# A change to a kernel

A Trainium2 kernel in Tile. Each change is traced through the code before it is run; then its result is given, and at the end why.

## The inputs

From the reference program:

~~~python
D_MODEL = 1024
BATCH = 1
SEQ = 1024
DEPTH = 1
DEC_BATCH = 8
DEC_SEQ = 1
PAST_LEN = 2048
PAGE_SIZE = 128
N_HEADS = 8
D_NOPE = 64
D_ROPE = 32
D_V = 64
Q_RANK = 384
KV_RANK = 256
ROPE_THETA = 10000.0
SM_SCALE = (D_NOPE + D_ROPE) ** -0.5
Q_BLOCK = 128
D_POOL = 512
POOL_WINDOWS = (2, 4, 8, 16)
N_POOL_GROUPS = len(POOL_WINDOWS)
POOL_GROUP = D_POOL // N_POOL_GROUPS
POOL_OUT_GROUP = D_MODEL // N_POOL_GROUPS
POOL_STATE = max(POOL_WINDOWS) - 1
D_FF = ((8 * D_MODEL // 3 + 255) // 256) * 256
IN_COLS = Q_RANK + KV_RANK + D_ROPE + D_POOL + 2 * D_MODEL
EPS = 1e-6
kernel_name = "mla_pool_parallel_gated_adaln_step"
_drawn_inputs = setup_inputs
def setup_inputs(seed: int = 0) -> dict:
    key = jax.random.key(seed)
    ks = iter(jax.random.split(key, 40))
    f32 = jnp.float32
    def nrm(shape, scale):
        return jax.random.normal(next(ks), shape, f32) * scale
    def gain(n):
        return 1.0 + 0.05 * jax.random.normal(next(ks), (DEPTH, n), f32)
    n_pages = PAST_LEN // PAGE_SIZE
    n_phys = (5 * DEC_BATCH * n_pages) // 4
    perm = jax.random.permutation(next(ks), n_phys)[: DEC_BATCH * n_pages]
    page_table = perm.reshape(DEC_BATCH, n_pages).astype(jnp.int32)
    return {
        "x_prompt": nrm((BATCH, SEQ, D_MODEL), 1.0),
        "x_sample": nrm((DEC_BATCH, DEC_SEQ, D_MODEL), 1.0),
        "cache_kv_latent": nrm((DEPTH, n_phys, PAGE_SIZE, KV_RANK), 1.0),
        "cache_k_rope": nrm((DEPTH, n_phys, PAGE_SIZE, D_ROPE), 1.0),
        "state_pool": nrm((DEPTH, DEC_BATCH, POOL_STATE, D_POOL), 1.0),
        "page_table": page_table,
        "c_prompt": nrm((BATCH, D_MODEL), 1.0),
        "c_sample": nrm((DEC_BATCH, D_MODEL), 1.0),
        "w_ada": nrm((DEPTH, D_MODEL, 6 * D_MODEL), D_MODEL ** -0.5),
        "b_ada": nrm((DEPTH, 6 * D_MODEL), 0.02),
        "g_norm1": gain(D_MODEL),
        "w_in": nrm((DEPTH, D_MODEL, IN_COLS), D_MODEL ** -0.5),
        "g_q_lat": gain(Q_RANK),
        "w_uq": nrm((DEPTH, Q_RANK, N_HEADS, D_NOPE + D_ROPE), Q_RANK ** -0.5),
        "g_kv_lat": gain(KV_RANK),
        "g_q_nope": gain(D_NOPE),
        "g_q_rope": gain(D_ROPE),
        "g_k_nope": gain(D_NOPE),
        "g_k_rope": gain(D_ROPE),
        "w_uk": nrm((DEPTH, KV_RANK, N_HEADS, D_NOPE), KV_RANK ** -0.5),
        "w_uv": nrm((DEPTH, KV_RANK, N_HEADS, D_V), KV_RANK ** -0.5),
        "w_attn_o": nrm((DEPTH, N_HEADS, D_V, D_MODEL), (N_HEADS * D_V) ** -0.5),
        "w_pool": nrm((DEPTH, N_POOL_GROUPS, POOL_GROUP, POOL_OUT_GROUP), POOL_GROUP ** -0.5),
        "s_pool": gain(D_MODEL),
        "w_out": nrm((DEPTH, D_MODEL, D_MODEL), D_MODEL ** -0.5),
        "g_norm2": gain(D_MODEL),
        "w_gu": nrm((DEPTH, D_MODEL, 2 * D_FF), D_MODEL ** -0.5),
        "w_down": nrm((DEPTH, D_FF, D_MODEL), D_FF ** -0.5),
    }
def setup_inputs(seed=0):
    import zlib
    import numpy as np
    out = dict(_drawn_inputs(seed))
    spreads = {}
    factors = {'cache_kv_latent': 4.802,
     'cache_k_rope': 8.0,
     'g_q_lat': 8.0,
     'g_q_nope': 8.0,
     'g_q_rope': 8.0,
     'g_k_nope': 8.0,
     's_pool': 3.064}
    for name, (base, spread) in spreads.items():
        noise = np.random.default_rng([zlib.crc32(name.encode()), seed]).standard_normal(out[name].shape)
        drawn = base * np.exp(spread * noise) if base else spread * noise
        out[name] = __import__('jax').numpy.asarray(drawn.astype(out[name].dtype))
    for name, factor in factors.items():
        out[name] = (out[name] * factor).astype(out[name].dtype)
    return out
~~~

## The kernel

This version passes the check below. Parts that the changes do not touch are left out, as marked.

~~~python
import numpy as np
from contextlib import ExitStack
import concourse.bacc as bacc
import concourse.bass as bass
import concourse.tile as tile
from concourse import mybir
from concourse.bass_utils import run_bass_kernel_spmd
F32 = mybir.dt.float32
F32R = mybir.dt.float32r
I32 = mybir.dt.int32
AF = mybir.ActivationFunctionType
ALU = mybir.AluOpType
AX = mybir.AxisListType
PSUM = bass.MemoryType.PSUM
DRAM = bass.MemoryType.DRAM
P = 128
DM = 1024
S = 1024
NB = 8
T = S + NB
C3 = T // 3
NCH = 3
H = 8
DN = 64
DR = 32
DH = DN + DR
QR = 384
KR = 256
NNAT = QR + KR + DR
DP = 512
FF = 2816
NF = FF // P
# ... lines 33 to 35 left out
NPHYS = 5 * NB * NPG // 4
EPS = 1e-6
# ... lines 38 to 44 stand in the diff
APUMP = (1,)
BATCHES = (3, 3, 2)
MB = max(BATCHES)
HB = 2
WNB = 3
WADA = 5
# ... lines 51 to 63 left out
PGN, RN = 2, 3
def _mm3(nc, out, sh, sl, mh, ml, first, last):
# ... lines 66 to 71 stand in the diff
    def __enter__(self):
        self.saved, self.tc.cur_priority = self.tc.cur_priority, self.mark
    def __exit__(self, *exc):
        self.tc.cur_priority = self.saved
class _K:
    def __init__(self, tc, I, O):
        self.tc, self.nc, self.I, self.O = tc, tc.nc, I, O
        self.ada_late = None
    def hi(self, eng, dst, src):
        nc = self.nc
        if eng == "a":
            nc.scalar.activation(dst, src, AF.Copy)
        elif eng == "p":
            nc.gpsimd.tensor_scalar(dst, src, 1.0, 0.0, ALU.mult, ALU.add)
        else:
            nc.vector.tensor_copy(dst, src)
    def split(self, dh, dl, src, eng="a", leng="v"):
        self.hi(eng, dh, src)
        e = self.nc.vector if leng == "v" else self.nc.gpsimd
        e.tensor_tensor(dl, src, dh.bitcast(F32), op=ALU.subtract)
    def weights(self, pool, src, kt, width, tag, eng="a", bufs=2, hbufs=None):
        nc = self.nc
        raw = pool.tile([P, kt, width], F32, name=tag + "_raw", tag=tag + "_raw", bufs=bufs)
        nc.sync.dma_start(raw, src)
        wh = pool.tile([P, kt, width], F32R, name=tag + "_hi", tag=tag + "_hi", bufs=hbufs or bufs)
        wl = pool.tile([P, kt, width], F32R, name=tag + "_lo", tag=tag + "_lo", bufs=hbufs or bufs)
        self.split(wh, wl, raw, eng)
        return wh, wl
# ... lines 100 to 102 left out
    def gate_weights(self, src, head=None):
# ... lines 104 to 113 left out
        nc, I = self.nc, self.I
# ... lines 115 to 117 left out
        acc = psp.tile([P, 512], F32, name="ada_ps", tag=ptag)
        for kt in range(8):
# ... lines 120 to 125 left out
        nc, I = self.nc, self.I
        acc = psp.tile([P, 512], F32, name="ada1", tag="tp")
# ... lines 128 to 141 left out
        acc = acc[:, 2 * P:2 * P + 18].rearrange("p (n c) -> p n c", n=2)
# ... lines 143 to 150 left out
    def ada_sum(self, i, pool, acc, g, dst):
        nc = self.nc
        e = pool.tile([P, P], F32, name="ada_e", tag="ada_e", bufs=2)
        nc.scalar.activation(e, acc[:, 0:P], AF.Copy)
        nc.tensor.matmul(acc[:, P:P + 9], e, self.esel, start=True, stop=True)
        nc.vector.tensor_scalar(self.mod[:, i, :], acc[:, P:P + 9], self.bada[:, i:i + 1], None, ALU.add)
        if g is not None:
            nc.vector.tensor_scalar(dst, self.mod[:, i, :], 1.0, g, ALU.add, ALU.mult)
# ... lines 159 to 170 left out
        tc, nc, I, O = self.tc, self.nc, self.I, self.O
        with ExitStack() as ctx:
            const = ctx.enter_context(tc.tile_pool(name="const", bufs=1))
            dram = ctx.enter_context(tc.tile_pool(name="dram", bufs=1, space=DRAM))
# ... lines 175 to 182 left out
            self.eps = const.tile([P, 1], F32, name="eps")
            nc.vector.memset(self.eps, EPS)
            self.sT = const.tile([P, 8, 32], F32, name="sT")
# ... lines 186 to 189 left out
            self.a2 = const.tile([P, 8, 9], F32, name="a2")
            self.ones = const.tile([P, P], F32, name="ones")
# ... lines 192 to 212 left out
        tc, nc, I, O = self.tc, self.nc, self.I, self.O
        xs = [hp.tile([P, T], F32, name=f"x{kt}", tag=f"hl{kt}") for kt in range(8)]
# ... lines 215 to 226 left out
            with tc.tile_pool(name="xp", bufs=1) as xp:
# ... lines 228 to 236 left out
                        sq = xp.tile([P, T], F32, name="sq", bufs=2)
# ... lines 238 to 246 left out
                sp = self.ps.tile([P, 16], F32, name="n1", tag="mm")
# ... lines 248 to 275 left out
                    hl = hp.tile([P, T], F32R, name="hl", tag=f"hl{kt}")
# ... lines 277 to 309 left out
        return [self.ps.tile([P, 512], F32, name=n, tag="mm") for n in ("pa", "pb")]
    def latents(self, tt, pa, pb, kt):
        cols = slice(0, P) if tt == 8 else slice(NB + tt * P, NB + (tt + 1) * P)
        for w0, w1, acc in ((0, 384, pa[:, :384]), (384, 672, pb[:, :288])):
# ... lines 314 to 316 left out
        nc, I = self.nc, self.I
# ... lines 318 to 334 left out
        tc, nc, I, O = self.tc, self.nc, self.I, self.O
# ... lines 336 to 347 left out
            rs = sm.tile([P, 3], F32, name="rs")
# ... lines 349 to 429 left out
        for tt in range(2, 8):
# ... lines 431 to 439 left out
        for _ in range(n):
            if next(self.fill, None) is None:
                break
    def gate_pools(self, c):
        tc = self.tc
        self.wts.append(c.enter_context(tc.tile_pool(name="wtp1", bufs=1, side="right")))
        wt = c.enter_context(tc.tile_pool(name="wtp", bufs=2, side="right"))
        self.nraw = self.nproj = 0
        gp = c.enter_context(tc.tile_pool(name="gp", bufs=1, side="right"))
        ev = c.enter_context(tc.tile_pool(name="ev", bufs=1, side="right"))
        ps = c.enter_context(tc.tile_pool(name="psg", bufs=2, space=PSUM))
        return gp, wt, ev, ps
    def proj(self, wpool, ps, src, tag="wt", head=None):
        nc = self.nc
        with _Urgent(self.tc, self.mark):
            raw = self.gate_weights(src, head)
            wh, wl = (self.wts[self.nproj % 2].tile([P, 8, P], F32R, name=tag + n) for n in ("_hi", "_lo"))
            self.nproj += 1
            self.split(wh, wl, raw, "a", GWL)
        for i in range(NCH):
            cs = slice(i * C3, (i + 1) * C3)
            acc = ps.tile([P, 512], F32, name="pj", tag="pj")[:, :C3]
            for kt in range(8):
                _mm3(nc, acc, wh[:, kt], wl[:, kt], self.hh[kt][:, cs], self.hl[kt][:, cs], kt == 0, kt == 7)
            yield i, cs, acc
    def gates(self, gp, wt, ev, ps):
        tc, nc, I, O = self.tc, self.nc, self.I, self.O
        stT = gp.tile([P, 4, NB, 15], F32, name="stT")
        nc.sync.dma_start(stT, I["stT"])
# ... lines 469 to 475 stand in the diff
                a2 = 0 <= k < 8
                self.ada_unit(i, wt, ps, "pj", self.gvec[:, 1, k:k + 1] if a2 else None,
                              self.a2[:, k] if a2 else None)
                break
        def gate_a(j):
            for i, cs, acc in self.proj(wt, ps, I["win_t"][4 + j], head=HOLD[1 + j + j // 2]):
                sa = ev.tile([P, C3], F32, name="sb", bufs=3)
                nc.scalar.activation(sa, acc, AF.Tanh, scale=0.5)
                self.dma(self.sga_d[j][:, cs], sa)
                if ADA[1]:
                    ada()
                yield 1
        for g in range(4):
# ... lines 489 to 501 left out
            a, sh = up, 1
# ... lines 503 to 513 left out
            st = ev.tile([P, NB], F32, name="st")
# ... lines 515 to 526 left out
                    pb = ps.tile([P, 512], F32, name="pj", tag="pj")[:, :C3]
# ... lines 528 to 552 left out
    def attention(self):
        tc, nc, I, O = self.tc, self.nc, self.I, self.O
        with ExitStack() as c:
            wk = c.enter_context(tc.tile_pool(name="awk", bufs=2))
            sm = c.enter_context(tc.tile_pool(name="asm", bufs=4))
# ... lines 558 to 662 left out
        tc, nc, I = self.tc, self.nc, self.I
# ... lines 664 to 699 left out
        nc, I = self.nc, self.I
        ap, wk, sm, ps = self.ap, self.wk, self.sm, self.ps
# ... lines 702 to 711 left out
        raws = []
# ... lines 713 to 779 left out
        nc, I = self.nc, self.I
        wk, sm, ps, ap = self.wk, self.sm, self.ps, self.ap
# ... lines 782 to 805 left out
        nc, wk, ps = self.nc, self.wk, self.ps
# ... lines 807 to 813 left out
        c0, ck, cq = (264, 0, 256) if b % 2 else (256, H, 0)
# ... lines 815 to 838 left out
    def decode_batch(self, f, m, nr, ssq):
        nc, I = self.nc, self.I
        wk, sm, ps, ap = self.wk, self.sm, self.ps, self.ap
        self.ropes(0)
        ssq, nr = ssq[:, :m], nr[:, :, :m]
        nc.scalar.activation(ssq, ssq, AF.Sqrt, scale=1.0 / DN, bias=self.eps)
        nc.vector.reciprocal(ssq, ssq)
        S = ap.tile([P, MB, NPG + 1, H], F32, name="S")[:, :m]
# ... lines 847 to 855 left out
        tm = ps.tile([P, 512], F32, name="tm", tag="d")
# ... lines 857 to 866 left out
        nc.scalar.activation(p, S, AF.Exp, scale=SM)
        acc = self.psa.tile([P, 512], F32, name="dacc", tag="da")
        W = KR + 1
# ... lines 870 to 880 left out
        def last():
            for j in range(m):
                ls = sm.tile([1, W], F32, name="lats", bufs=1)
                nc.vector.memset(ls[:, KR:W], 1.0)
                nc.sync.dma_start(ls[:, 0:KR], self.lat_s_d[f + j:f + j + 1])
                nc.tensor.matmul(acc[32 * j:32 * j + 8, :W], p[0:1, j, NPG], ls, start=False,
                                 stop=True, tile_position=(0, 32 * j))
            tp = ps.tile([P, 512], F32, name="dtp", tag="d")
            tv = tp[:, :16 * m].rearrange("p (k j h) -> p k j h", k=2, j=m)
            for j in range(m):
                rr = sm.tile([NB, 1], F32, name="drr")
                nc.vector.reciprocal(rr, acc[32 * j:32 * j + 8, KR:W])
                ol = sm.tile([NB, KR], F32, name="dol")
                nc.vector.tensor_scalar(ol, acc[32 * j:32 * j + 8, :KR], rr, None, ALU.mult)
                for k in range(2):
                    nc.tensor.transpose(tv[:, k, j], ol[:, k * P:(k + 1) * P], self.ident[:NB, :NB])
            nc.vector.tensor_copy(self.oL[:, :, f:f + m, :], tv)
        return [(lambda t=t: rnd(t)) for t in range(NPG)] + [last]
    def decode_out(self):
        nc, I, ps, wk = self.nc, self.I, self.ps, self.wk
        wuv = self.pg.tile([P, 2, 512], F32, name="wuv", tag="pg", bufs=PGB)
        nc.sync.dma_start(wuv, I["w_uv"].rearrange("(k p) c -> p k c", p=P))
        o = ps.tile([P, 4, NB], F32, name="dout", tag="d")
        for h in range(H):
            r0 = (h % 2) * DN
            for k in range(2):
                nc.tensor.matmul(o[r0:r0 + DN, h // 2], wuv[:, k, h * DN:(h + 1) * DN], self.oL[:, k, :, h],
                                 start=(k == 0), stop=(k == 1), tile_position=(0, r0))
        os = self.sm.tile([P, 4, NB], F32, name="dos")
        nc.vector.tensor_copy(os, o)
        nc.sync.dma_start(self.o_d[:, :, 0:NB].rearrange("a p c -> p a c"), os)
# ... lines 912 to 935 stand in the diff
            def heads(k, i):
                ot = m(f"c1_{22 + i}" if k == 3 else f"c1_{16 + 2 * k + i}", "ot")
                nc.sync.dma_start(two(ot), seg(self.o_d[k], i))
                os[i][k] = [m(f"c0_{24 + 2 * i + n}" if k == 3 else f"c{i}_{2 * k + n}", "os", F32R) for n in range(2)]
# ... lines 940 to 979 stand in the diff
                gates_in(0, j)
            gt1, gt2 = self.mod[:, 16:24, :], self.mod[:, 40:48, :]
            sh2 = self.mod[:, 24:32, :]
            nc.vector.tensor_scalar(gt1, gt1, 0.5, None, ALU.mult)
# ... lines 984 to 991 stand in the diff
                      for j in range(8)]
# ... lines 993 to 1005 stand in the diff
                    xr = xw.tile([P, T2], F32, name="xr")
                    nc.sync.dma_start(two(xr), seg(I["xT"][j], i))
                    acc = ps.tile([P, 2, 512], F32, name="pj", tag="mm")[:, :, :HC]
                    for h in range(2):
                        cs = slice(h * HC, (h + 1) * HC)
# ... lines 1011 to 1017 stand in the diff
                        t = xw.tile([P, NB], F32, name="gas")
                        nc.vector.tensor_tensor(t, acc[:, 0, :NB], gt1[:, j, 0:8], op=ALU.mult)
                        nc.vector.tensor_tensor(x[:, :NB], t, xr[:, :NB], op=ALU.add)
# ... lines 1021 to 1222 stand in the diff
    pos = np.concatenate([np.arange(S), np.full(P, PAST)]).astype(f)
    ang = (pos[:, None] * inv[None, :]).astype(f)
    tab = np.concatenate([np.cos(ang), np.sin(ang)], 1).astype(f)
    ropet = np.ascontiguousarray(tab.reshape(9, P, DR).transpose(1, 0, 2))
# ... lines 1227 to 1229 left out
    for g, w in enumerate(WINDOWS):
# ... lines 1231 to 1234 left out
    return {"ropet": ropet, "icnt": icnt, "mask": mask, "esel": esel.reshape(P, 9), "ident": np.eye(P, dtype=f)}
def _coltiles(w):
    k, n = w.shape
    return w.reshape(k // P, P, n // P, P).transpose(2, 1, 0, 3)
def _layout(inp):
# ... lines 1240 to 1247 left out
    d = {
        "xT": x.T.reshape(8, P, T),
        "cT": cc.T.reshape(8, P, 9).transpose(1, 0, 2),
        "wada_t": _coltiles(a["w_ada"][0]),
# ... lines 1252 to 1254 left out
        "win_t": _coltiles(w_in[:, NNAT:]),
        "w_uq": a["w_uq"][0].reshape(QR, H * DH),
        "w_uk": a["w_uk"][0].reshape(KR, H * DN),
        "w_uv": a["w_uv"][0].reshape(KR, H * DN),
        "gains": np.broadcast_to(np.concatenate([a[n][0] for n in ("g_q_lat", "g_kv_lat", "g_q_nope", "g_q_rope",
                                                                   "g_k_nope", "g_k_rope")]), (P, 832)),
        "stT": a["state_pool"][0].transpose(2, 0, 1).reshape(4, P, NB, 15).transpose(1, 0, 2, 3),
        "wpool_t": a["w_pool"][0].reshape(4, P, 2, P).transpose(0, 2, 1, 3).reshape(8, P, 1, P),
# ... lines 1263 to 1269 stand in the diff
        "cnat": np.concatenate([lat, np.ones((NPHYS, PG, 1), np.float32)], 2),
    }
    d.update(_tables())
    return {k: np.ascontiguousarray(v) for k, v in d.items()}
_OUT = {
    "yT": [8, P, T],
# ... lines 1276 to 1282 left out
def _program(arrays):
    nc = bacc.Bacc("TRN2", target_bir_lowering=False, num_devices=1)
    I = {k: nc.dram_tensor(k, v.shape, mybir.dt.from_np(v.dtype), kind="ExternalInput").ap() for k, v in arrays.items()}
    O = {k: nc.dram_tensor("o_" + k, s, F32, kind="ExternalOutput").ap() for k, s in _OUT.items()}
# ... lines 1287 to 1303 left out
~~~

## The check

Each version is built for the chip and then run in the instruction-level simulator with its race detector on. The run must end, and the outputs must be finite and agree with the reference within bounds. A version can fail by a data race, a semaphore race, a deadlock, NaN or inf, wrong values, a read of memory that it has not written, or a refusal by the build. The simulator fills memory that was never written with NaN and refuses most reads of bytes that still belong to an earlier tile. Tile gives a tile its slot at its first write; tiles of one tag take their slots in the order in which the code first writes them, while other ready work may be reordered; a deadlock over slots is found when the kernel is built.

## Change 1, to the kernel above

~~~diff
--- before.py
+++ after.py
@@ -38,7 +38,6 @@
 SM = float(DH) ** -0.5
 WINDOWS = (2, 4, 8, 16)
 NEG = -1.0e30
-PARTS = (4, 4, 3)
 T2 = T // 2
 HC = T // 4
 PUMP = (0,)
@@ -66,6 +65,8 @@
     nc.tensor.matmul(out, sh, mh, start=first, stop=False)
     nc.tensor.matmul(out, sh, ml, start=False, stop=False)
     nc.tensor.matmul(out, sl, mh, start=False, stop=last)
+def two(ap):
+    return ap.rearrange("p (h n) -> p h n", h=2)
 class _Urgent:
     def __init__(self, tc, mark):
         self.tc, self.mark = tc, mark
@@ -469,7 +470,7 @@
         icnt = gp.tile([P, 4, 16], F32, name="icnt")
         nc.sync.dma_start(icnt, I["icnt"])
         spool = self.gvec[:, 2, :]
-        units = iter(range(16, 48))
+        units = iter(range(16, 40))
         def ada():
             for i in units:
                 k = i - 32
@@ -912,24 +913,21 @@
     def back(self, c):
         tc, nc, I, O = self.tc, self.nc, self.I, self.O
         M = c.enter_context(tc.tile_pool(name="M", bufs=1, side="right"))
-        W = c.enter_context(tc.tile_pool(name="W", bufs=1))
-        fw = c.enter_context(tc.tile_pool(name="fw", bufs=3))
-        sp = c.enter_context(tc.tile_pool(name="sp", bufs=1))
-        self.M, self.W, self.fw, self.sp = M, W, fw, sp
+        self.W = c.enter_context(tc.tile_pool(name="W", bufs=1))
+        fw = self.fw = c.enter_context(tc.tile_pool(name="fw", bufs=4))
+        self.sp = c.enter_context(tc.tile_pool(name="sp", bufs=1))
         self.x1_d = self.dram.tile([8, P, T], F32, name="x1_d")
-        self.act_d = self.dram.tile([NF, P, T], F32, name="act_d")
-        m = lambda tag, name, dt=F32: M.tile([P, T2], dt, name=name, tag=tag)
-        self.m = m
-        seg = lambda ap, i: ap.rearrange("p (h n) -> p h n", h=2)[:, :, i * HC:(i + 1) * HC]
-        self.seg = seg
-        two = lambda t: t.rearrange("p (h n) -> p h n", h=2)
+        self.cmb_d = self.dram.tile([7, NF // 2, P, 2, HC], F32, name="cmb_d")
+        self.ws_d = self.dram.tile([4, 4, P, NF // 2, P], F32, name="ws_d")
+        m = self.m = lambda tag, name, dt=F32: M.tile([P, T2], dt, name=name, tag=tag)
+        seg = self.seg = lambda ap, i: two(ap)[:, :, i * HC:(i + 1) * HC]
         with ExitStack() as r:
             pm = r.enter_context(tc.tile_pool(name="pm", bufs=2, space=PSUM))
             ps = r.enter_context(tc.tile_pool(name="psb", bufs=3, space=PSUM))
             xo = r.enter_context(tc.tile_pool(name="xo", bufs=1))
             xw = r.enter_context(tc.tile_pool(name="xw", bufs=2))
             os = [[None] * 4, [None] * 4]
-            six = [[m(f"c{i}_{8 + j}", "six") for j in range(8)] for i in range(2)]
+            six = [m(f"c1_{8 + j}", "six") for j in range(8)]
             wl = [[m(f"c1_{24 + 2 * n + q}", "wl", F32R) for q in range(2)] for n in range(2)]
             sa, gb = [{}, {}], [{}, {}]
             mh, ml = [[], []], [[], []]
@@ -940,40 +938,43 @@
                 self.split(*os[i][k], ot, "a")
             def gates_in(i, j):
                 sa[i][j] = xo.tile([P, T2], F32, name="sa2", tag=f"x{j}") if i else m(f"c1_{16 + j}", "sa2")
-                gb[i][j] = m(f"c0_{16 + j}", "gb2")
+                gb[i][j] = m(f"c0_{16 + j}", "gb2") if i else xo.tile([P, T2], F32, name="gb2", tag=f"x{j}")
                 nc.sync.dma_start(two(sa[i][j]), seg(self.sga_d[j], i))
                 nc.sync.dma_start(two(gb[i][j]), seg(self.gB_d[j], i))
-            def rest(i, j):
-                t = sp.tile([P, T2], F32, name="mt", tag=f"s{j % 4}")
-                for h in range(2):
-                    cs = slice(h * HC, (h + 1) * HC)
-                    acc = pm.tile([P, 512], F32, name="pm", tag="pm")[:, :HC]
-                    w = [z[j // 4].rearrange("p (j n) -> p j n", n=T2 // 4)[:, j % 4, :P] for z in wl]
-                    _mm3(nc, acc, *w, os[i][3][0][:, cs], os[i][3][1][:, cs], True, True)
-                    nc.vector.tensor_tensor(t[:, cs], acc, six[i][j][:, cs], op=ALU.add)
-                nc.vector.scalar_tensor_tensor(t, sa[i][j], 1.0, t, op0=ALU.add, op1=ALU.mult)
+            def wo(j, n):
+                raw = m(f"c0_{16 + j % 3}", "wo_raw")[:, :512].rearrange("p (k m) -> p k m", k=4)
+                nc.sync.dma_start(raw, I["wo_t"][j])
+                w = [m(f"c0_{19 + 2 * (j % 2) + z}", "wo", F32R)[:, :n * P].rearrange("p (k m) -> p k m", k=n)
+                     for z in range(2)]
+                self.split(*w, raw[:, 0:n], "a")
+                return raw, w
+            last = lambda j: [z[j // 4].rearrange("p (j n) -> p j n", n=T2 // 4)[:, j % 4, :P] for z in wl]
+            def mix(i, j, t):
                 nc.gpsimd.tensor_tensor(t, gb[i][j], t, op=ALU.add)
                 mh[i].append(m(f"c{i}_{j}", "mh", F32R))
                 ml[i].append(m(f"c{i}_{8 + j}", "ml", F32R))
                 self.split(mh[i][j], ml[i][j], t, "a")
-            for k in range(3):
-                for i in range(2):
+            def rest(j):
+                t = self.sp.tile([P, T2], F32, name="mt", tag=f"s{j % 4}")
+                for h in range(2):
+                    cs = slice(h * HC, (h + 1) * HC)
+                    acc = pm.tile([P, 512], F32, name="pm", tag="pm")[:, :HC]
+                    _mm3(nc, acc, *last(j), os[1][3][0][:, cs], os[1][3][1][:, cs], True, True)
+                    nc.vector.tensor_tensor(t[:, cs], acc, six[j][:, cs], op=ALU.add)
+                nc.vector.scalar_tensor_tensor(t, sa[1][j], 1.0, t, op0=ALU.add, op1=ALU.mult)
+                mix(1, j, t)
+            for i in (1, 0):
+                for k in range(3):
                     heads(k, i)
             for j in range(8):
-                raw = m(f"c0_{16 + j % 3}", "wo_raw")[:, :512].rearrange("p (k m) -> p k m", k=4)
-                nc.sync.dma_start(raw, I["wo_t"][j])
-                wh, wlo = (m(f"c0_{19 + 2 * (j % 2) + n}", "wo", F32R)[:, :384].rearrange("p (k m) -> p k m", k=3)
-                           for n in range(2))
-                self.split(wh, wlo, raw[:, 0:3], "a")
-                w = [z[j // 4].rearrange("p (j n) -> p j n", n=T2 // 4)[:, j % 4, :P] for z in wl]
-                self.split(*w, raw[:, 3], "a")
-                for i in range(2):
-                    for h in range(2):
-                        cs = slice(h * HC, (h + 1) * HC)
-                        acc = pm.tile([P, 512], F32, name="pm", tag="pm")[:, :HC]
-                        for k in range(3):
-                            _mm3(nc, acc, wh[:, k], wlo[:, k], os[i][k][0][:, cs], os[i][k][1][:, cs], k == 0, k == 2)
-                        nc.scalar.activation(six[i][j][:, cs], acc, AF.Copy)
+                raw, w = wo(j, 3)
+                self.split(*last(j), raw[:, 3], "a")
+                for h in range(2):
+                    cs = slice(h * HC, (h + 1) * HC)
+                    acc = pm.tile([P, 512], F32, name="pm", tag="pm")[:, :HC]
+                    for k in range(3):
+                        _mm3(nc, acc, w[0][:, k], w[1][:, k], os[1][k][0][:, cs], os[1][k][1][:, cs], k == 0, k == 2)
+                    nc.scalar.activation(six[j][:, cs], acc, AF.Copy)
             for i in range(2):
                 heads(3, i)
             for j in range(8):
@@ -984,8 +985,66 @@
             onesr = xw.tile([P, P], F32R, name="onesr", bufs=1)
             nc.scalar.activation(onesr, self.ones, AF.Copy)
             for j in range(8):
-                rest(0, j)
-            self.comb = []
+                raw, w = wo(j, 4)
+                acc = ps.tile([P, 2, 512], F32, name="pj", tag="mm")[:, :, :HC]
+                for h in range(2):
+                    cs = slice(h * HC, (h + 1) * HC)
+                    for k in range(4):
+                        _mm3(nc, acc[:, h], w[0][:, k], w[1][:, k], os[0][k][0][:, cs], os[0][k][1][:, cs], k == 0,
+                             k == 3)
+                t = self.sp.tile([P, T2], F32, name="mt", tag=f"s{j % 4}")
+                nc.vector.scalar_tensor_tensor(two(t), two(sa[0][j]), 1.0, acc, op0=ALU.add, op1=ALU.mult)
+                mix(0, j, t)
+            def norm(i, x1, st, cm, tiles):
+                rs = xw.tile([P, T2], F32, name="rstd2", bufs=1)
+                nc.scalar.activation(two(rs), st, AF.Sqrt, scale=1.0 / DM, bias=self.eps)
+                nc.vector.reciprocal(rs, rs)
+                yield
+                def act(j):
+                    x = x1[j]
+                    nc.vector.tensor_tensor(x, x, rs, op=ALU.mult)
+                    if i == 0:
+                        ts = xw.tile([P, NB], F32, name="gas")
+                        nc.vector.tensor_tensor(ts, x[:, :NB], self.a2[:, j, 0:8], op=ALU.mult)
+                    nc.scalar.activation(x, x, AF.Identity, scale=self.a2[:, j, 8:9], bias=sh2[:, j, 8:9])
+                    if i == 0:
+                        nc.vector.tensor_tensor(x[:, :NB], ts, sh2[:, j, 0:8], op=ALU.add)
+                def put(o, q, src):
+                    self.split(cm[o][0][q // 2][:, q % 2], cm[o][1][q // 2][:, q % 2], src, "a")
+                n1, n2 = slice(0, HC), slice(HC, T2)
+                for o in range(2):
+                    for q in range(4):
+                        act(2 * q + o)
+                        put(o, q, x1[2 * q + o][:, n1])
+                        yield
+                tm = tiles()
+                for r2 in range(2):
+                    for q in range(2):
+                        b11, b21 = x1[4 * r2 + 2 * q], x1[4 * r2 + 2 * q + 1]
+                        t1, t2, t3, t4 = (z[:, q * HC:(q + 1) * HC] for z in tm[r2])
+                        nc.vector.tensor_tensor(t1, b11[:, n2], b11[:, n1], op=ALU.subtract)
+                        nc.gpsimd.tensor_tensor(t3, b21[:, n2], b11[:, n2], op=ALU.subtract)
+                        nc.vector.tensor_tensor(t2, b21[:, n2], t1, op=ALU.subtract)
+                        nc.gpsimd.tensor_tensor(t4, b21[:, n1], t2, op=ALU.subtract)
+                    yield
+                for o, k in ((2, 1), (3, 2), (4, 0), (5, None), (6, 3)):
+                    for r2 in range(2):
+                        if k is None:
+                            for q in (2 * r2, 2 * r2 + 1):
+                                put(o, q, x1[2 * q + 1][:, n2])
+                        else:
+                            self.split(cm[o][0][r2], cm[o][1][r2], tm[r2][k].rearrange("p (q n) -> p q n", q=2), "a")
+                        yield
+            def weights(f):
+                raws = []
+                for n in range(2):
+                    raw = fw.tile([P, 8, P], F32, name="fraw")
+                    nc.sync.dma_start(raw, I["wgu_t"][n * NF + f])
+                    raws.append(raw)
+                return self.left(raws[0][:, 0::2], raws[0][:, 1::2], raws[1][:, 0::2], raws[1][:, 1::2], 4)
+            temps = lambda: [[self.sp.tile([P, T2], F32, name="tcm", tag=f"s{k}") for k in range(4)],
+                             [xw.tile([P, T2], F32, name="tcm", tag=t) for t in ("sqh", "sqh", "sql", "sql")]]
+            self.comb, todo = [], iter(())
             for i in range(2):
                 st = ps.tile([P, 2, 512], F32, name="st2", tag="mm")[:, :, :HC]
                 x1 = [xo.tile([P, T2], F32, name="x1b", tag=f"x{j}") if i else m(f"c1_{16 + j}", "x1a")
@@ -993,13 +1052,16 @@
                 sqs = []
                 def stat(j):
                     for h in range(2):
-                        for n in range(2):
-                            nc.tensor.matmul(st[:, h], onesr, sqs[j][n][:, h * HC:(h + 1) * HC],
-                                             start=(j == 0 and n == 0), stop=(j == 7 and n == 1))
+                        cs = slice(h * HC, (h + 1) * HC)
+                        if j == 7:
+                            nc.tensor.matmul(st[:, h], self.ones, sqs[j][:, cs], start=False, stop=True)
+                        else:
+                            for n in range(2):
+                                nc.tensor.matmul(st[:, h], onesr, sqs[j][n][:, cs], start=(j == 0 and n == 0), stop=False)
                 for j in range(8):
                     raw = fw.tile([P, 8, P], F32, name="fraw")
                     nc.sync.dma_start(raw, I["wout_t"][j])
-                    wh, wlo = (W.tile([P, 8, P], F32R, name="wout", tag=f"w{3 + 2 * (j % 2) + n}") for n in range(2))
+                    wh, wlo = (self.W.tile([P, 8, P], F32R, name="wout", tag=f"w{3 + 2 * (j % 2) + n}") for n in range(2))
                     self.split(wh, wlo, raw, "a", WOE[j])
                     if i == 0:
                         gates_in(1, j)
@@ -1011,7 +1073,7 @@
                         for k in range(8):
                             _mm3(nc, acc[:, h], wh[:, k], wlo[:, k], mh[i][k][:, cs], ml[i][k][:, cs], k == 0, k == 7)
                     if i == 0:
-                        rest(1, j)
+                        rest(j)
                     x = x1[j]
                     nc.vector.scalar_tensor_tensor(two(x), acc, gt1[:, j, 8:9], two(xr), op0=ALU.mult, op1=ALU.add)
                     if i == 0:
@@ -1021,202 +1083,186 @@
                     nc.sync.dma_start(seg(self.x1_d[j], i), two(x))
                     sq = xw.tile([P, T2], F32, name="sq2", bufs=1)
                     nc.scalar.activation(sq, x, AF.Square)
-                    sqh = xw.tile([P, T2], F32R, name="sqh")
-                    sql = xw.tile([P, T2], F32R, name="sql")
-                    self.split(sqh, sql, sq, "a")
-                    sqs.append((sqh, sql))
+                    if j == 7:
+                        sqs.append(sq)
+                    else:
+                        sqs.append([xw.tile([P, T2], F32R, name=z, tag=z) for z in ("sqh", "sql")])
+                        self.split(*sqs[j], sq, "a")
                     if j:
                         stat(j - 1)
+                    for _ in range(3):
+                        next(todo, None)
                 stat(7)
-                rs = xw.tile([P, T2], F32, name="rstd2", bufs=1)
-                nc.scalar.activation(two(rs), st, AF.Sqrt, scale=1.0 / DM, bias=self.eps)
-                nc.vector.reciprocal(rs, rs)
-                for j in range(8):
-                    x = x1[j]
-                    nc.vector.tensor_tensor(x, x, rs, op=ALU.mult)
-                    if i == 0:
-                        ts = xw.tile([P, NB], F32, name="gas")
-                        nc.vector.tensor_tensor(ts, x[:, :NB], self.a2[:, j, 0:8], op=ALU.mult)
-                    nc.scalar.activation(x, x, AF.Identity, scale=self.a2[:, j, 8:9], bias=sh2[:, j, 8:9])
-                    if i == 0:
-                        nc.vector.tensor_tensor(x[:, :NB], ts, sh2[:, j, 0:8], op=ALU.add)
-                cm = self.combos(i, 4)
-                for r2 in range(2):
-                    self.combine(cm, r2, [(x1[4 * r2 + 2 * q], x1[4 * r2 + 2 * q + 1]) for q in range(2)])
-                self.comb.append(cm)
-        self.feed_forward(c, gt2)
-    def combos(self, i, n):
+                for _ in todo:
+                    pass
+                self.comb.append(self.combos(i))
+                todo = norm(i, x1, st, self.comb[i], temps)
+            first = weights(0)
+            for _ in todo:
+                pass
+        self.feed_forward(c, gt2, weights, first)
+    def combos(self, i):
         return [[[self.m(f"c{i}_{14 * r + 2 * o + hl}", "cmb", F32R).rearrange("p (q n) -> p q n", q=2)
-                  for r in range((n + 1) // 2)] for hl in range(2)] for o in range(7)]
-    def combine(self, cm, r, pairs):
-        nc = self.nc
-        n = len(pairs)
-        b = [[z[:, 0:HC] for z in p] + [z[:, HC:T2] for z in p] for p in pairs]
-        T1, T2_, T3, T4 = (self.sp.tile([P, T2], F32, name="tcm", tag=f"s{k}").rearrange("p (q n) -> p q n", q=2)
-                           for k in range(4))
-        for q, (b11, b21, b12, b22) in enumerate(b):
-            nc.vector.tensor_tensor(T1[:, q], b12, b11, op=ALU.subtract)
-            nc.gpsimd.tensor_tensor(T3[:, q], b22, b12, op=ALU.subtract)
-            nc.vector.tensor_tensor(T2_[:, q], b22, T1[:, q], op=ALU.subtract)
-            nc.gpsimd.tensor_tensor(T4[:, q], b21, T2_[:, q], op=ALU.subtract)
-        for o, src in enumerate((0, 1, T2_, T3, T1, 3, T4)):
-            hi, lo = (cm[o][hl][r] for hl in range(2))
-            if isinstance(src, int):
-                for q in range(n):
-                    self.split(hi[:, q], lo[:, q], b[q][src], "a")
-            else:
-                self.split(hi[:, :n], lo[:, :n], src[:, :n], "a")
+                  for r in range(2)] for hl in range(2)] for o in range(7)]
+    def sums(self, s, a11, a12, a21, a22):
+        tt = self.nc.gpsimd.tensor_tensor
+        tt(s[0], a21, a22, op=ALU.add)
+        tt(s[1], s[0], a11, op=ALU.subtract)
+        tt(s[2], a11, a21, op=ALU.subtract)
+        tt(s[3], a12, s[1], op=ALU.subtract)
     def left(self, a11, a12, a21, a22, n):
-        nc = self.nc
-        s1, s2, s3, s4 = (self.sp.tile([P, T2], F32, name="scm", tag=f"s{k}")[:, :n * P].rearrange(
-            "p (k m) -> p k m", k=n) for k in range(4))
-        nc.gpsimd.tensor_tensor(s1, a21, a22, op=ALU.add)
-        nc.gpsimd.tensor_tensor(s2, s1, a11, op=ALU.subtract)
-        nc.gpsimd.tensor_tensor(s3, a11, a21, op=ALU.subtract)
-        nc.gpsimd.tensor_tensor(s4, a12, s2, op=ALU.subtract)
+        s = [self.sp.tile([P, T2], F32, name="scm", tag=f"s{k}")[:, :n * P].rearrange("p (k m) -> p k m", k=n)
+             for k in range(4)]
+        self.sums(s, a11, a12, a21, a22)
         out = []
-        for o, src in enumerate((a11, a12, s2, s3, s1, s4, a22)):
+        for o, src in enumerate((a11, a12, s[1], s[2], s[0], s[3], a22)):
             w = self.W.tile([P, 8, P], F32R, name="wst", tag=f"w{o}")
             self.split(w[:, 0:n], w[:, 4:4 + n], src, "a")
             out.append((w[:, 0:n], w[:, 4:4 + n]))
         return out
-    def product(self, acc, o, w, cm, n, more=False):
-        nc = self.nc
-        kw = dict(skip_group_check=True) if more else {}
-        for q in range(n):
-            (sh, sl), mh, ml = w[o], cm[o][0][q // 2][:, q % 2], cm[o][1][q // 2][:, q % 2]
-            nc.tensor.matmul(acc, sh[:, q], mh, start=(q == 0 and not more), stop=False, **kw)
-            nc.tensor.matmul(acc, sh[:, q], ml, start=False, stop=False, **kw)
-            nc.tensor.matmul(acc, sl[:, q], mh, start=False, stop=(q == n - 1), **kw)
-    def feed_forward(self, c, gt2):
+    def feed_forward(self, c, gt2, weights, w):
         tc, nc, I, O = self.tc, self.nc, self.I, self.O
         ps = c.enter_context(tc.tile_pool(name="psf", bufs=8, space=PSUM))
-        bank = lambda name: ps.tile([P, 512], F32, name=name, tag="f")[:, :HC]
+        bank = lambda name: ps.tile([P, 512], F32, name=name, tag="f")
+        def mm(acc, sh, sl, mh, ml, first, last, more):
+            kw = dict(skip_group_check=True) if more else {}
+            nc.tensor.matmul(acc, sh, mh, start=first and not more, stop=False, **kw)
+            nc.tensor.matmul(acc, sh, ml, start=False, stop=False, **kw)
+            nc.tensor.matmul(acc, sl, mh, start=False, stop=last, **kw)
         with tc.tile_pool(name="ffe", bufs=2) as ev:
             t = lambda name: ev.tile([P, HC], F32, name=name)
+            units = [(j, p0, n) for j in range(4) for p0, n in ((0, 4), (4, 4), (8, 3))]
+            st, b12 = [None, None], [None, None]
             for f in range(NF):
-                raws = []
-                for n in range(2):
-                    raw = self.fw.tile([P, 8, P], F32, name="fraw")
-                    nc.sync.dma_start(raw, I["wgu_t"][n * NF + f])
-                    raws.append(raw)
-                w = self.left(raws[0][:, 0::2], raws[0][:, 1::2], raws[1][:, 0::2], raws[1][:, 1::2], 4)
-                run = lambda acc, o, i, more=False: self.product(acc, o, w, self.comb[i], 4, more)
-                b, p1, u2, u4, c11, sg, act, d, u22 = ([None, None] for _ in range(9))
+                if f:
+                    w = weights(f)
+                def run(acc, o, i, more=False):
+                    cm = self.comb[i][o]
+                    for q in range(4):
+                        mm(acc, w[o][0][:, q], w[o][1][:, q], cm[0][q // 2][:, q % 2], cm[1][q // 2][:, q % 2], q == 0,
+                           q == 3, more)
+                if f % 2 == 0:
+                    st = [ev.tile([P, 7, HC], F32, name="stg", tag=f"stg{i}", bufs=1) for i in range(2)]
+                    b12 = [ev.tile([P, HC], F32, name="b12", tag=f"b12{i}", bufs=1) for i in range(2)]
+                    n1, n2 = [z[:, 0] for z in st], b12
+                else:
+                    n1, n2 = [z[:, 1] for z in st], [z[:, 5] for z in st]
+                b, p1, u2, u4, d = ([None, None] for _ in range(5))
                 for i in range(2):
-                    b[i] = bank("fb")
+                    b[i] = bank("fb")[:, :HC]
                     run(b[i], 0, i)
                     p1[i] = t("p1")
                     nc.scalar.activation(p1[i], b[i], AF.Copy)
                 for i in range(2):
-                    a = bank("fa")
+                    a = bank("fa")[:, :HC]
                     run(a, 1, i)
-                    c11[i] = t("c11")
-                    nc.vector.tensor_tensor(c11[i], a, p1[i], op=ALU.add)
+                    nc.vector.tensor_tensor(n1[i], a, p1[i], op=ALU.add)
                 for i in range(2):
                     run(b[i], 2, i, True)
                     u2[i] = t("u2")
                     nc.scalar.activation(u2[i], b[i], AF.Copy)
                 for i in range(2):
-                    d[i] = bank("fd")
+                    d[i] = bank("fd")[:, :HC]
                     run(d[i], 3, i)
-                    nc.scalar.activation(c11[i], c11[i], AF.Silu)
+                    nc.scalar.activation(n1[i], n1[i], AF.Silu)
                 for i in range(2):
                     run(b[i], 4, i, True)
                     u4[i] = t("u4")
                     nc.scalar.activation(u4[i], b[i], AF.Copy)
-                    u22[i] = t("u22")
-                    nc.vector.tensor_tensor(u22[i], d[i], u4[i], op=ALU.add)
+                    nc.vector.tensor_tensor(u4[i], d[i], u4[i], op=ALU.add)
                 for i in range(2):
                     run(b[i], 5, i, True)
-                    sg[i] = t("sg")
-                    nc.scalar.activation(sg[i], b[i], AF.Silu)
-                    act[i] = ev.tile([P, T2], F32, name="act")
-                    nc.gpsimd.tensor_tensor(act[i][:, HC:], sg[i], u22[i], op=ALU.mult)
+                    nc.scalar.activation(n2[i], b[i], AF.Silu)
+                    nc.gpsimd.tensor_tensor(n2[i], n2[i], u4[i], op=ALU.mult)
                 for i in range(2):
                     run(d[i], 6, i, True)
                     nc.vector.tensor_tensor(u2[i], d[i], u2[i], op=ALU.add)
-                    nc.gpsimd.tensor_tensor(act[i][:, :HC], c11[i], u2[i], op=ALU.mult)
-                    nc.sync.dma_start(self.seg(self.act_d[f], i), act[i].rearrange("p (h n) -> p h n", h=2))
+                    nc.gpsimd.tensor_tensor(n1[i], n1[i], u2[i], op=ALU.mult)
+                    if f % 2:
+                        z, tt = st[i], nc.vector.tensor_tensor
+                        tt(z[:, 4], b12[i], z[:, 0], op=ALU.subtract)
+                        tt(z[:, 3], z[:, 5], b12[i], op=ALU.subtract)
+                        tt(z[:, 2], z[:, 5], z[:, 4], op=ALU.subtract)
+                        tt(z[:, 6], z[:, 1], z[:, 2], op=ALU.subtract)
+                        nc.sync.dma_start(self.cmb_d[:, f // 2, :, i].rearrange("o p n -> p o n"), z)
+                if f == 0:
+                    for k in range(40, 48):
+                        self.gate_late(k, ev, bank)
+                elif units:
+                    j, p0, n = units.pop(0)
+                    raws = []
+                    for k in range(2):
+                        raw = self.fw.tile([P, 8, P], F32, name="fraw")
+                        for z in range(2):
+                            nc.sync.dma_start(raw[:, 4 * z:4 * z + n], I["wdn_t"][j + 4 * k][z][:, p0:p0 + n])
+                        raws.append(raw)
+                    s = ev.tile([P, 4, 4, P], F32, name="dsum", bufs=1)
+                    self.sums([s[:, k, :n] for k in range(4)], raws[0][:, 0:n], raws[0][:, 4:4 + n], raws[1][:, 0:n],
+                              raws[1][:, 4:4 + n])
+                    for k in range(4):
+                        nc.sync.dma_start(self.ws_d[k, j][:, p0:p0 + n], s[:, k, :n])
         xp = c.enter_context(tc.tile_pool(name="xp2", bufs=1))
         xs = []
-        for j in (0, 4, 1, 5, 2, 6, 3, 7):
+        for j in range(8):
             x = xp.tile([P, T], F32, name="xacc", tag=f"xa{j}")
             nc.sync.dma_start(x, self.x1_d[j])
-            xs.append((j, x))
-        xs = [x for _, x in sorted(xs, key=lambda z: z[0])]
+            xs.append(x)
         smp = xp.tile([P, 8, NB], F32, name="smp")
         nc.vector.memset(smp, 0.0)
-        def add(mt, i, h, acc):
+        def add(mt, i, h, acc, final):
             c0 = h * T2 + i * HC
             s0 = NB if c0 == 0 else 0
             x = xs[mt][:, c0 + s0:c0 + HC]
             nc.vector.scalar_tensor_tensor(x, acc[:, s0:], gt2[:, mt, 8:9], x, op0=ALU.mult, op1=ALU.add)
             if s0:
                 nc.vector.tensor_tensor(smp[:, mt], acc[:, :NB], smp[:, mt], op=ALU.add)
-        def out(mt, i, h):
-            c0 = h * T2 + i * HC
-            if c0 == 0:
-                x = xs[mt][:, :NB]
-                nc.vector.tensor_tensor(smp[:, mt], smp[:, mt], gt2[:, mt, 0:8], op=ALU.mult)
-                nc.vector.tensor_tensor(x, x, smp[:, mt], op=ALU.add)
-            nc.sync.dma_start(O["yT"][mt][:, c0:c0 + HC], xs[mt][:, c0:c0 + HC])
-        f0 = 0
-        for part, n in enumerate(PARTS):
-            cms = [self.combos(i, n) for i in range(2)]
-            for r in range((n + 1) // 2):
+                if final:
+                    x = xs[mt][:, :NB]
+                    nc.vector.tensor_tensor(smp[:, mt], smp[:, mt], gt2[:, mt, 0:8], op=ALU.mult)
+                    nc.vector.tensor_tensor(x, x, smp[:, mt], op=ALU.add)
+            if final:
+                nc.sync.dma_start(O["yT"][mt][:, c0:c0 + HC], xs[mt][:, c0:c0 + HC])
+        tags = [f"c{i}_{14 * r + 2 * o + hl}" for o in range(7) for i in range(2) for r in range(2) for hl in range(2)]
+        NP, nw = NF // 2, 0
+        acc = {}
+        for n, (o, s, blk, dm, h, new, final) in enumerate((
+                (0, None, (0, 0), 0, 0, True, False), (2, 1, None, 4, 0, False, False), (4, 0, None, 4, 1, False, False),
+                (5, 3, None, 0, 1, False, True), (1, None, (0, 1), 0, 0, True, True), (3, 2, None, 4, 1, True, True),
+                (6, None, (1, 1), 4, 0, False, True))):
+            bh, bl = [], []
+            for q in range(NP):
+                z = self.sp.tile([P, T2], F32, name="cml", tag=f"s{q % 4}")
+                nc.sync.dma_start(two(z), self.cmb_d[o, q])
+                bh.append(self.m(tags[22 * (n % 2) + 2 * q], "bh", F32R))
+                bl.append(self.m(tags[22 * (n % 2) + 2 * q + 1], "bl", F32R))
+                self.split(bh[q], bl[q], z, "a")
+            for j in range(4):
+                ws = []
+                for p0, k in ((0, 6), (6, 5)):
+                    raw = self.fw.tile([P, 8, P], F32, name="fraw")[:, :k]
+                    src = self.ws_d[s, j] if blk is None else I["wdn_t"][j + 4 * blk[0]][blk[1]]
+                    nc.sync.dma_start(raw, src[:, p0:p0 + k])
+                    hl = [self.W.tile([P, 8, P], F32R, name="wdn", tag=f"w{(2 * nw + z) % 6}")[:, :k] for z in range(2)]
+                    nw += 1
+                    self.split(*hl, raw, "a")
+                    ws += [(hl[0][:, q], hl[1][:, q]) for q in range(k)]
                 for i in range(2):
-                    pairs = []
-                    for q in range(2 * r, min(n, 2 * r + 2)):
-                        z = xp.tile([P, 2, T2], F32, name="actr")
-                        for k in range(2):
-                            nc.sync.dma_start(z[:, k].rearrange("p (h n) -> p h n", h=2),
-                                              self.seg(self.act_d[f0 + 2 * q + k], i))
-                        pairs.append((z[:, 0], z[:, 1]))
-                    self.combine(cms[i], r, pairs)
-            for j in range(4):
-                raws = []
-                for k in range(2):
-                    raw = self.fw.tile([P, 8, P], F32, name="fraw")[:, :2 * n]
-                    nc.sync.dma_start(raw, I["wdn_t"][j + 4 * k][:, f0:f0 + 2 * n])
-                    raws.append(raw)
-                w = self.left(raws[0][:, 0::2], raws[0][:, 1::2], raws[1][:, 0::2], raws[1][:, 1::2], n)
-                run = lambda acc, o, i, more=False: self.product(acc, o, w, cms[i], n, more)
-                last = part == len(PARTS) - 1
-                b, d = [None, None], [None, None]
-                for i in range(2):
-                    b[i] = bank("fb")
-                    run(b[i], 0, i)
-                    add(j, i, 0, b[i])
-                for i in range(2):
-                    a = bank("fa")
-                    run(a, 1, i)
-                    add(j, i, 0, a)
-                    if last:
-                        out(j, i, 0)
-                for i in range(2):
-                    run(b[i], 2, i, True)
-                    add(j + 4, i, 0, b[i])
-                for i in range(2):
-                    d[i] = bank("fd")
-                    run(d[i], 3, i)
-                    add(j + 4, i, 1, d[i])
-                for i in range(2):
-                    run(b[i], 4, i, True)
-                    add(j + 4, i, 1, b[i])
-                    if last:
-                        out(j + 4, i, 1)
-                for i in range(2):
-                    run(b[i], 5, i, True)
-                    add(j, i, 1, b[i])
-                    if last:
-                        out(j, i, 1)
-                for i in range(2):
-                    run(d[i], 6, i, True)
-                    add(j + 4, i, 0, d[i])
-                    if last:
-                        out(j + 4, i, 0)
-            f0 += 2 * n
+                    cs = slice(i * HC, (i + 1) * HC)
+                    if new:
+                        acc[i, j] = bank("fc")[:, :HC]
+                    for q in range(NP):
+                        mm(acc[i, j], *ws[q], bh[q][:, cs], bl[q][:, cs], q == 0, q == NP - 1, not new)
+                    add(j + dm, i, h, acc[i, j], final)
+    def gate_late(self, i, pool, bank):
+        nc = self.nc
+        w = self.fw.tile([P, 8, P], F32, name="fraw")
+        nc.sync.dma_start(w, self.I["wada_t"][i])
+        acc = bank("ada_ps")
+        for kt in range(8):
+            j = kt % 4
+            nc.tensor.matmul(acc[32 * j:32 * j + 32, 0:P], self.sT[:, kt, :], w[:, kt], start=(kt < 4), stop=(kt >= 4),
+                             tile_position=(0, 32 * j))
+        self.ada_sum(i, pool, acc, None, None)
 def _tables():
     f = np.float32
     inv = (f(1.0) / (f(10000.0) ** (np.arange(0, DR, 2, dtype=f) / f(DR)))).astype(f)
@@ -1263,7 +1309,7 @@
         "wo_t": _coltiles(a["w_attn_o"][0].reshape(H * DN, DM)),
         "wout_t": _coltiles(a["w_out"][0]),
         "wgu_t": _coltiles(a["w_gu"][0]),
-        "wdn_t": _coltiles(a["w_down"][0]),
+        "wdn_t": _coltiles(a["w_down"][0]).reshape(8, P, NF // 2, 2, P).transpose(0, 3, 1, 2, 4),
         "ptab": np.stack([a["page_table"].reshape(-1), np.concatenate(
             [a["page_table"][sum(BATCHES[:i]):sum(BATCHES[:i]) + n].T.reshape(-1) for i, n in enumerate(BATCHES)])])[None],
         "cpack": np.concatenate([latT, kr], 2),
~~~

### Trace

1. The hunks, in order.
 - Constants: `PARTS` goes and `two` becomes a module function. The ada `units` stop at 40.
 - `back` head: `fw` goes to 4 bufs; DRAM tiles `cmb_d` and `ws_d` replace `act_d`; `six` exists only for i=1 (tags c1_8..15).
 - Front half: `gb[0]` moves to the `xo` tags, and helpers `wo`, `mix`, `rest(j)` appear. For i=0 a new loop runs `wo(j, 4)`, 24 matmuls into an "mm" bank, an evacuation into `mt` and `mix(0, j, t)`.
 - `norm` becomes a generator interleaved with the i=1 loop. `stat(7)` uses `self.ones`; temporaries borrow tags sqh/sql.
 - `feed_forward`: `stg`, `b12`, `dsum`, late gates, then a down projection by seven products over eight banks.
 - `_layout`: `wdn_t` becomes [8, 2, P, 11, P].

2. Ada units: do gt1, sh2 and a2 still get written? Units 16..39 cover gt1 (16..23), sh2 (24..31) and a2 (k = i - 32 for 32..39). gt2 (40..47) comes from `self.gate_late(k, ev, bank)` at f=0, ahead of the first `add` that reads it. Closed.

3. Down projection algebra. The old order gave P0 to (j,0), P1 to (j,0), P0+P2 to (j+4,0), P3 to (j+4,1), +P4 to (j+4,1), +P5 to (j,1), and P3+P6 to (j+4,0). The new table runs o = 0, 2, 4, 5 on one accumulator, then o=1 `new`, o=3 `new`, and o=6 on top of o=3. The destinations match, and each of the four quadrants has one `final`. Weight sums: o=2 takes s[1], o=4 s[0], o=5 s[3], o=3 s[2], the order in `left`. `stg`: z4 = b12 - b11, z3 = b22 - b12, z2 = b22 - z4, z6 = b21 - z2, as in the old `combine`. Eight accumulators fill eight banks, and each new one takes the bank of an accumulator already added. Closed.

4. `wdn_t`: even k is index [0], odd k is [1]. `sums` gets j even, j odd, j+4 even, j+4 odd, like the old 0::2 and 1::2 slices. Units: 12, consumed at f=1..12, before any `ws_d` read. Closed.

5. `norm(0)` inside i=1: can the sqh slots lock? Step 11 (j=3) takes both sqh slots for tm[1]. sqs[4] then waits for a split at step 13 or 17, later in the code. Those splits depend on x1a and cm[0], not on sqs[4], and ready work may be reordered. t2 needs sqs[3] freed by `stat(3)`, which also needs nothing from sqs[4]. Closed.

6. Front half, M tags (bufs=1). `heads` gives `os[i][k]` the tags `f"c0_{24 + 2 * i + n}" if k == 3 else f"c{i}_{2 * k + n}"`. For i=0: k=0 holds c0_0, c0_1; k=1 holds c0_2, c0_3; k=2 holds c0_4, c0_5; k=3 holds c0_24, c0_25. `mix(0, j, t)` takes `m(f"c{i}_{j}", "mh", F32R)`, that is c0_j, and ml at c0_{8+j}. Question: who still needs c0_0..c0_5 when mh[0][0..5] are first written?

7. The removed code reduced k=0..2 for both halves into `six` before any `rest(0, j)`, and `rest` then read only `os[i][3]`. The new loop reads `os[0][k]` for `k in range(4)` at every j from 0 to 7. So os[0][0] on c0_0 is read last by the j=7 matmuls, and mh[0][0] cannot get c0_0 before they have run. The same holds for j=1..5 with c0_1..c0_5.

8. Can the j=7 matmuls run without mh[0][0]? They need an "mm" bank from `psb`, bufs=3, tile [P, 2, 512] F32. Each bank tile is freed by the `scalar_tensor_tensor` into `t`, tag `s{j % 4}` of `sp`, bufs=1.
 - j=0: acc0 to t on s0. gb is added in place; the split into mh[0][0] waits for c0_0, so s0 stays held.
 - j=1, 2, 3: the same on s1, s2, s3, with the splits waiting for c0_1, c0_2, c0_3. Three accumulators have been recycled so far.
 - j=4: acc4 is computed; its `t` wants s0, still held by t of j=0.
 - j=5 and j=6: acc5 and acc6 want s1 and s2, both held. All three "mm" slots are now occupied by acc4, acc5, acc6.
 - j=7: acc7 has no slot.
 The circle: acc7's slot waits for acc4's evacuation, that waits for s0, s0 for the split into mh[0][0], that for c0_0, and c0_0 for the j=7 matmuls that write acc7.

9. Can reordering break the circle? mh[0][6] and mh[0][7] sit on c0_6 and c0_7, which `os` does not use, but t of j=6 comes after t of j=2 on s2 and t of j=7 after t of j=3 on s3, and tiles of one tag are first written in code order. acc4 cannot leave by another route: its only reader is the evacuation into `t`. Freeing c0_0 early is impossible because `_mm3` at j=7 reads `os[0][0][0][:, cs]`. Other "mm" users come later in the code. Other holders could only shrink the slots. The circle stands on every schedule.

10. Does i=1 have the same overlap? mh[1][j] on c1_j meets os[1][0..2] on c1_0..c1_5, but their products went into `six` in the first j loop, and `rest(j)` reads only os[1][3] (c0_26, c0_27). No circle there. `gb[1][j]` on c0_{16+j} follows the `wo` tiles on c0_16..c0_22, whose last reader is the blocked loop itself.

11. Space, briefly: `fw` grows by 4096 bytes while the old `actr` (4128) leaves the xp2 phase. With `xo` and `xw` at 33856 bytes, the earlier phase reaches 50240 against the old peak of 49696, some 544 bytes more. The constants are partly left out, so the full total cannot be formed.

12. Weighing: the algebra, layouts and late gates close. The one fault is the slot cycle through c0_0, s0 and the three "mm" banks. It is independent of data and timing, and slot deadlocks are found while the kernel is built, ahead of any run. The forecast is a deadlock reported at build time.

Verdict before the run: it deadlocks (chance of passing: 4 in 100).

### Result

The version deadlocked.

~~~text
DeadlockException: Deadlock detected!
Tile wout_12022 (needed by I-12024, InstActivation from kernel.py::84) is waiting for a slot of tag 'w3' of pool 'W' (bufs=1); all of that tag's slots are held by wout_11840.
Tile wout_12115 (needed by I-12117, InstActivation from kernel.py::84) is waiting for a slot of tag 'w5' of pool 'W' (bufs=1); all of that tag's slots are held by wout_11929.
Tile fraw_12392 (needed by I-12393, InstDMACopy from kernel.py::1063) is waiting for a slot of tag 'fraw' (without tag= or offset=, a tile's tag is its name) of pool 'fw' (bufs=4); all of that tag's slots are held by fraw_12020, fraw_12113, fraw_12206, fraw_12299.
Tile sa2_12212 (needed by I-12214, InstDMACopy from kernel.py::942) is waiting for a slot of tag 'x4' of pool 'xo' (bufs=1); all of that tag's slots are held by gb2_11507.
Tile sa2_12305 (needed by I-12307, InstDMACopy from kernel.py::942) is waiting for a slot of tag 'x5' of pool 'xo' (bufs=1); all of that tag's slots are held by gb2_11511.
Tile sa2_12398 (needed by I-12400, InstDMACopy from kernel.py::942) is waiting for a slot of tag 'x6' of pool 'xo' (bufs=1); all of that tag's slots are held by gb2_11515.
Tile xr_12030 (needed by I-12031, InstDMACopy from kernel.py::1069) is waiting for a slot of tag 'xr' (without tag= or offset=, a tile's tag is its name) of pool 'xw' (bufs=2); all of that tag's slots are held by xr_11848, xr_11937.
Tile sa2_12491 (needed by I-12493, InstDMACopy from kernel.py::942) is waiting for a slot of tag 'x7' of pool 'xo' (bufs=1); all of that tag's slots are held by gb2_11519.
Tile mh_11559 (needed by I-11561, InstActivation from kernel.py::84) is waiting for a slot of tag 'c0_0' of pool 'M' (bufs=1); all of that tag's slots are held by os_11222.
Tile mh_11597 (needed by I-11599, InstActivation from kernel.py::84) is waiting for a slot of tag 'c0_1' of pool 'M' (bufs=1); all of that tag's slots are held by os_11223.
[cut]
~~~

## Trying a fix

Steps 7 and 8 found it. The cut message shows mh_11559 waiting for c0_0, held by os_11222, and mh_11597 for c0_1, held by os_11223. A repair must give os[0][0..2] tags outside mh[0]; c1_0..c1_5 fall idle after the first j loop.

~~~diff
--- before.py
+++ after.py
@@ -935,5 +935,5 @@
                 ot = m(f"c1_{22 + i}" if k == 3 else f"c1_{16 + 2 * k + i}", "ot")
                 nc.sync.dma_start(two(ot), seg(self.o_d[k], i))
-                os[i][k] = [m(f"c0_{24 + 2 * i + n}" if k == 3 else f"c{i}_{2 * k + n}", "os", F32R) for n in range(2)]
+                os[i][k] = [m(f"c0_{24 + 2 * i + n}" if k == 3 else f"c1_{2 * k + n}", "os", F32R) for n in range(2)]
                 self.split(*os[i][k], ot, "a")
             def gates_in(i, j):
~~~

os[0][0..2] now follow os[1][0..2] on c1_0..c1_5, whose last readers, the first j loop, need nothing of half 0. mh[0][j] finds c0_j empty, so s0..s3 and the three mm slots turn over; mh[1][j] comes only after the new loop. The new wait also delays the ot tiles and sa[0], but closes no circle. No space is added. What remains is a fault hidden behind the deadlock, such as the space total with its left-out constants. Chance of passing: 83 in 100.

The patched version passed the check.

The run confirms that the slot cycle is gone and that steps 2 to 5 hide no second failure; the patched version was not run on a chip. The patch cures the fault and keeps all of the change, giving up the chance to split `os[0][0..2]` during the first j loop. "A repair must give" new tags to `os[0][0..2]` is too strong: moving `mh[0]` would break the same link. The staging link could be broken as well: a fifth tag for `t` in the new loop would take acc4 and leave acc7 a slot, at the cost of one more `[P, T2]` tile, whose room the left-out constants keep from being counted.

## Why change 1 failed

The rule: a single-buffer tag passes on only after the last use of its tile, so no product may need a slot that its own inputs keep closed. It comes from the tags in `heads` and `mix` and from the statement that tiles of one tag are first written in code order. Before the change, k=0..2 of both halves were reduced into `six` ahead of any `rest`, so the same tags were free by then.

On a chip. The build stops while the instructions are being ordered, so no program exists and nothing reaches a chip.

The trace in hindsight. The forecast was right. Step 7 decided it, by seeing that the new loop reads `os[0][k]` "at every j from 0 to 7", and steps 8 and 9 closed the circle. Steps 1, 8 and 12 call the "mm" slots banks, but a `[P, 2, 512]` F32 tile takes 4 KiB per partition, which is two banks. Step 8 also counts three accumulators recycled before j=4, but by its own account four, acc0 to acc3, have left for s0 to s3; with acc4 to acc6 in the three slots that makes seven, and acc7 is the one without a place.

Step 2 rests partly on left-out lines, since the calls of `ada()` are only partly printed; step 11 says itself that its total cannot be formed. The pass of the patched version bears both out as far as the check goes. It also settles step 5: the patched version still borrows `sqh` and `sql` for the temporaries of `norm(0)`, and it builds without a deadlock. Step 10 holds too, since `mh[1]` keeps its tags.

To carry over. When a two-phase reduction is merged into one loop, list which tiles now stay live to the last trip, and check that no output of an earlier trip takes their single-buffer tag while its staging and PSUM slots run out before that last trip.
